# A change to a kernel

A Trainium2 kernel in Tile. Each change is traced through the code before it is run; then its result is given, and at the end why.

## The inputs

From the reference program:

~~~python
D_MODEL = 1024
BATCH = 1
SEQ = 1024
DEPTH = 1
DEC_BATCH = 8
DEC_SEQ = 8
PAST_LEN = 4096
PAGE_SIZE = 128
N_HEADS = 16
N_KV_HEADS = 4
HEAD_DIM = 64
Q_PER_KV = N_HEADS // N_KV_HEADS
ATTN_WIDTH = N_HEADS * HEAD_DIM
KV_WIDTH = N_KV_HEADS * HEAD_DIM
WINDOW = 128
BLOCK = 128
SSM_WIDTH = D_MODEL // 2
SSM_GROUP = 16
SSM_GROUPS = SSM_WIDTH // SSM_GROUP
SSM_STATE = 64
DT_MIN = 1e-3
DT_MAX = 1e-1
D_FF = 2816
IN_WIDTH = ATTN_WIDTH + 2 * KV_WIDTH + SSM_WIDTH + 2 * D_MODEL
SPLIT_POINTS = (
    ATTN_WIDTH,
    ATTN_WIDTH + KV_WIDTH,
    ATTN_WIDTH + 2 * KV_WIDTH,
    ATTN_WIDTH + 2 * KV_WIDTH + SSM_WIDTH,
    ATTN_WIDTH + 2 * KV_WIDTH + SSM_WIDTH + D_MODEL,
)
RMS_EPS = 1e-6
NEG_BIG = -1e30
kernel_name = 'hybrid_swa_sink_s5_macaron_step'
~~~

The reference program's inputs, by name, type and shape:

~~~text
x_prompt: float32 [1, 1024, 1024]
x_sample: float32 [8, 8, 1024]
cache_k_win: float32 [1, 8, 128, 4, 64]
cache_v_win: float32 [1, 8, 128, 4, 64]
state_ssm_re: float32 [1, 8, 32, 64]
state_ssm_im: float32 [1, 8, 32, 64]
ffn_a_norm: float32 [1, 1024]
ffn_a_gate: float32 [1, 1024, 2816]
ffn_a_up: float32 [1, 1024, 2816]
ffn_a_down: float32 [1, 2816, 1024]
mix_norm: float32 [1, 1024]
w_in: float32 [1, 1024, 4096]
attn_sinks: float32 [1, 16]
ssm_lambda_re: float32 [1, 32, 64]
ssm_lambda_im: float32 [1, 32, 64]
ssm_log_dt: float32 [1, 32]
ssm_b_re: float32 [1, 32, 64, 16]
ssm_b_im: float32 [1, 32, 64, 16]
ssm_c_re: float32 [1, 32, 16, 64]
ssm_c_im: float32 [1, 32, 16, 64]
ssm_d: float32 [1, 512]
glu_a: float32 [1, 512, 1024]
glu_b: float32 [1, 512, 1024]
w_out: float32 [1, 1024, 1024]
ffn_b_norm: float32 [1, 1024]
ffn_b_gate: float32 [1, 1024, 2816]
ffn_b_up: float32 [1, 1024, 2816]
ffn_b_down: float32 [1, 2816, 1024]
final_norm: float32 [1024]
~~~

## The kernel

This version passes the check below. Parts that the changes do not touch are left out, as marked.

~~~python
import math
from contextlib import ExitStack
import concourse.bass as bass
import concourse.tile as tile
from concourse import mybir
F32 = mybir.dt.float32
F32R = mybir.dt.float32r
AF = mybir.ActivationFunctionType
OP = mybir.AluOpType
D = 1024
KC = 8
QC = 272
# ... lines 13 to 15 left out
NFF = 22
# ... lines 17 to 55 left out
class Kern:
    def __init__(s, ctx, tc, a, o):
# ... lines 58 to 61 left out
        s.psum = E(tc.tile_pool(name="psum", bufs=1, space=bass.MemoryType.PSUM))
# ... lines 63 to 67 left out
        s.side = None
# ... lines 69 to 71 left out
    def bank(s, tag, name):
        return s.psum.tile([128, 512], F32, tag=tag, bufs={"d": 3, "a": 2, "b": 2, "m": 1}[tag], name=name)
# ... lines 74 to 79 left out
    def small(s, shape, name, bufs=1):
# ... lines 81 to 86 left out
    def mm3(s, ps, ops, every=8, more=False):
# ... lines 88 to 96 left out
        for _ in range(n):
# ... lines 98 to 127 left out
    def spread(s, c, r, ph):
        ps = s.bank("m", f"rbc{ph}_{c}")
# ... lines 130 to 184 left out
    def start(s, g):
# ... lines 186 to 231 left out
        def bc(sub, e):
            i0 = T0[sub, e]
            ps = s.bank("m", f"rbp{sub}{e}")
# ... lines 235 to 279 left out
        ps = [s.bank(t, f"xtr0_{k}") for k, t in enumerate("mdddaabb")]
# ... lines 281 to 291 left out
        p4 = [s.bank(t, f"xtr3_{h}") for h, t in enumerate("dddb")]
# ... lines 293 to 295 left out
        def tr1(k):
            b = bt[k] = s.bank("d", f"xtr5_{k}")
# ... lines 298 to 378 left out
        def before(p, k):
            for f in todo.get((p, k), ()):
                f()
        for _ in s.plain("a", w, hid, before):
            pass
        for _ in prep:
# ... lines 385 to 401 left out
    def norm_steps(s, c, ph, g, raw=None):
# ... lines 403 to 405 left out
        def one():
            ps = s.bank("m", f"ssp{ph}_{c}")
# ... lines 408 to 437 left out
    def plain(s, ph, w, hid, before=None):
        TE = s.nc.tensor
        p = 0
        for sub in range(2):
            for j in range(2):
                for e in range(2):
                    pg, pu = (s.bank("ab"[p % 2], f"{x}c{ph}{j}_{sub}{e}") for x in "gu")
                    for k in range(KC):
# ... lines 446 to 450 left out
                        if before:
                            before(p, k)
# ... lines 453 to 463 left out
    def plain_unit(s, ph):
        w, wr, hid = {}, {}, {}
        class U:
# ... lines 467 to 486 left out
            def main(u):
                u.more(1)
                def before(p, k):
                    if p == 0 and k in (4, 5, 6, 7):
                        u.split(1, ("gate", "up")[k % 2], k // 2 - 2)
                yield from s.plain(ph, w, hid, before)
        return U()
    def g_stage(s, ph):
        nc = s.nc
        V, A, P = nc.vector, nc.scalar, nc.gpsimd
        units = [[(j, 0), (j, 1)] for j in range(2, NFF)]
        N = len(units)
# ... lines 499 to 505 left out
        def load(n):
            if n >= N:
                return
            j = units[n][0][0]
# ... lines 510 to 554 left out
        def p1(n, e):
            j, sub = units[n][e]
            x = s.bank("ab"[n % 2], f"X{ph}{j}_{sub}")
# ... lines 558 to 562 left out
        def p6(n, e):
            j, sub = units[n][e]
# ... lines 565 to 569 left out
        def p5(n, e):
            j, sub = units[n][e]
            d = st[n, e]
            d["V"] = s.bank("d", f"V{ph}{j}_{sub}")
            yield from prod(d["V"], n, "s1", sub, "t1", False)
            yield
        def p2(n, e):
            j, sub = units[n][e]
            d = st[n, e]
            y = s.bank("d", f"Y{ph}{j}_{sub}")
# ... lines 580 to 583 left out
        def p7(n, e):
            j, sub = units[n][e]
# ... lines 586 to 590 left out
        def p4(n, e):
            j, sub = units[n][e]
            d = st[n, e]
            yield from prod(d["X"], n, "a22", sub, "t4", True)
            V.tensor_mul(d["h1"], d["h1"], d["X"][:, :QC])
            yield
        def p3(n, e):
            j, sub = units[n][e]
            d = st[n, e]
            yield from prod(d["V"], n, "s4", sub, "b22", True)
            V.tensor_add(d["u"], d["u"], d["V"][:, :QC])
            A.activation(d["u"], d["u"], AF.Silu)
            V.tensor_mul(d["h2"], d["h2"], d["u"])
            o = sub * HC
            nc.gpsimd.dma_start(s.hd[j, :, o:o + HC], hid[j][:, o:o + HC])
            yield
        class U:
            long = True
            def load(u):
                load(0)
            def prep(u):
                for i in range(-1, LEAD):
                    for f in tasks(i):
                        f()
                        yield
            def main(u):
                s.hop_live = True
                for i, (kind, n) in enumerate(steps):
                    if kind == "P1":
                        load(n + 1)
                    es = range(len(units[n]))
                    if kind in ("P1", "P6", "P5"):
                        parts = [{"P1": p1, "P6": p6, "P5": p5}[kind](n, e) for e in es]
                    elif kind == "P27":
                        parts = [p2(n, 0), p7(n, 0)] + ([p7(n, 1), p2(n, 1)] if len(es) > 1 else [])
                    else:
                        parts = [f(n, e) for e in es for f in (p4, p3)]
                    fs = tasks(i + LEAD)
                    total = 2 * len(parts)
                    done = 0
                    for p in parts:
                        for _ in p:
                            done += 1
                            while fs and len(fs) > (total - done) * 2:
                                fs.pop(0)()
                            if fs:
                                fs.pop(0)()
                            yield None if n < N - 1 else "load" if kind in ("P1", "P6") or i < len(steps) - 3 else "open"
                    for f in fs:
                        f()
                s.hop = {}
        return U()
    def need_h(s, c):
        if s.hready < c + 1:
            s.makeh(c)
    def d_unit(s, ph, js, last=None):
        nc = s.nc
        stt = {}
        class U:
            st = stt
            def load(u):
                st = u.st
                for j in js:
                    r = s.B([128, D], f"rdown{ph}{j}", F32)
                    nc.sync.dma_start(r, s.a[f"ffn_{ph}_down"][0, j * 128:(j + 1) * 128, :])
                    st[j] = r
                    r = s.B([128, T], f"rhid{ph}{j}", F32)
                    nc.sync.dma_start(r, s.hd[j])
                    s.hid[j] = r
                if js[0] == 0:
                    s.need_x(0)
            def prep(u):
                st = u.st
                eng = s.nc.vector
                for j in js:
                    hi, lo = s.B([128, T], f"hidh{ph}{j}"), s.B([128, T], f"hidl{ph}{j}")
                    s.split(s.hid[j], hi, lo, eng)
                    s.hid[j] = hi, lo
                    yield
                    s.wsplit(st, j, [128, D], f"dn{ph}{j}", eng)
                    yield
            def one(u, m, c):
# ... lines 673 to 679 stand in the diff
                nc.vector.scalar_tensor_tensor(xs, ps[:, :n], 0.5, xs, op0=OP.mult, op1=OP.add)
            def main(u):
                if last is None:
                    order = [(0, 0), (0, 1), (1, 0), (1, 1), (0, 2), (1, 2)] + [(m, c) for m in range(2, KC) for c in range(3)]
                    for i, (m, c) in enumerate(order):
                        yield from u.one(m, c)
                        if i % 2:
                            yield
                    return
                for c in range(3):
                    for m in range(KC):
                        yield from u.one(m, c)
                        s.sq_add(c, m, last[0])
                        yield
                    s.sq_flush()
                    s.pending += s.norm_steps(c, *last)
        return U()
    def last_unit(s, ph, js):
        nc = s.nc
        V, A, TE = nc.vector, nc.scalar, nc.tensor
        u = s.d_unit(ph, js)
        st = u.st
        xt, rs = {}, {}
        def main():
            rs["g"] = s.B([128, D], "gfin", F32)
            nc.sync.dma_start(rs["g"], s.a["final_norm"].unsqueeze(0).to_broadcast([128, D]))
            def trans(i):
                o, m = i * 128, 128 if i < 8 else 64
                xt[i] = s.B([128, D], f"xf{i}", F32)
                for hf in range(2):
                    ps = s.bank("ab"[hf], f"xft{i}_{hf}")
                    for q in range(4):
                        TE.transpose(ps[:m, q * 128:(q + 1) * 128], s.x[hf * 4 + q][:, o:o + m], s.id)
                    A.activation(xt[i][:m, hf * 512:(hf + 1) * 512], ps[:m], AF.Copy)
            trans(0)
            yield
            for i in range(9):
                o, m = i * 128, 128 if i < 8 else 64
                if i < 8:
                    trans(i + 1)
                x = xt[i]
                two = s.small([128, 2], "ssq2", 2)
                for hf in range(2):
                    sl = slice(hf * 512, hf * 512 + 512)
                    ps = s.bank("d", f"psl{i}_{hf}")
                    yield from s.mm3(ps[:m], [(s.hid[j][0][:, o:o + m], s.hid[j][1][:, o:o + m], st[j][0][:, sl], st[j][1][:, sl]) for j in js])
                    V.scalar_tensor_tensor(x[:m, sl], ps[:m], 0.5, x[:m, sl], op0=OP.mult, op1=OP.add)
                    jk = s.sm([128, 512], f"jk{i}_{hf}")
                    A.activation(jk[:m], x[:m, sl], AF.Square, accum_out=two[:m, hf:hf + 1])
                    if hf == 0 and i:
                        out(i - 1)
                    if hf:
                        rstd(i, m, two)
                    yield
            out(8)
        def rstd(i, m, two):
            ms, rs[i] = s.small([128, 1], "msf", 2), s.small([128, 1], "rf", 2)
            V.tensor_add(ms[:m], two[:m, 0:1], two[:m, 1:2])
            V.tensor_scalar(ms[:m], ms[:m], 1.0 / D, 1e-6, op0=OP.mult, op1=OP.add)
            nc.gpsimd.tensor_tensor(rs[i][:m], ms[:m], s.mhalf[:m, 0:1], op=OP.pow)
        def out(i):
            o, m = i * 128, 128 if i < 8 else 64
            x = xt[i]
            dst = s.o[0][0, o:o + 128, :] if i < 8 else s.o[1].rearrange("b t d -> (b t) d")
            for hf in range(2):
                sl = slice(hf * 512, hf * 512 + 512)
                V.scalar_tensor_tensor(x[:m, sl], x[:m, sl], rs[i][:m], rs["g"][:m, sl], op0=OP.mult, op1=OP.mult)
                (nc.sync, nc.scalar)[hf].dma_start(dst[:, sl], x[:m, sl])
        u.main = main
        return u
    def ssm_setup(s):
        nc, a = s.nc, s.a
        V, A = nc.vector, nc.scalar
        s.tab1, s.tab2, s.tab3 = s.dr([NG, 128, 320], "tab1"), s.dr([NG, 128, 256], "tab2"), s.dr([NG, 128, 256], "tab3")
        kpad = s.dr([16, NG, 256], "kpad")
        prm, ae, inp = s.B([128, 34, 32], "prm", F32), s.B([128, T], "ae", F32), s.B([128, 2, 512], "ssmin", F32)
        s.keep = s.small([128, 3, 32], "keep")
        free = list(range(34))
        def P():
            return prm[:, free.pop(0), :]
        lam = s.sm([32, 2, 128], "lam")
        for i, n in enumerate(("ssm_lambda_re", "ssm_lambda_im")):
            for h in range(2):
                nc.gpsimd.dma_start(lam[:, i, h * 64:(h + 1) * 64], a[n][0])
        ldt = P()
        nc.gpsimd.dma_start(ldt, a["ssm_log_dt"].to_broadcast([128, NG]))
        dT = s.small([16, NG], "dT")
        with nc.allow_non_contiguous_dma(reason="one value per channel"):
            nc.gpsimd.dma_start(dT, a["ssm_d"][0].rearrange("(g c) -> c g", c=16))
        def load_part(q):
            t = inp[:, q % 2, :]
            g0 = 4 * q
            for dst, hf, n in ((0, 0, "ssm_b_re"), (0, 1, "ssm_b_im"), (64, 0, "ssm_b_im"), (64, 1, "ssm_b_re")):
                nc.gpsimd.dma_start(t[hf * 64:(hf + 1) * 64, dst:dst + 64].rearrange("n (g c) -> n g c", g=4),
                                  a[n][0, g0:g0 + 4].rearrange("g n c -> n g c"))
            for dst, n in ((128, "ssm_c_re"), (192, "ssm_c_im"), (256, "ssm_c_im"), (320, "ssm_c_re")):
                nc.gpsimd.dma_start(t[0:64, dst:dst + 64], a[n][0, g0:g0 + 4].rearrange("g c n -> (g c) n"))
        load_part(0)
        load_part(1)
        z = s.sm([16, 512], "zero")
        nc.gpsimd.memset(z, 0.0)
# ... lines 781 to 787 stand in the diff
        V.tensor_copy(lr, ps[:, 0:32])
        V.tensor_copy(li, ps[:, 32:64])
        yield
        e, c, p0 = P(), P(), P()
        V.memset(e, EULER)
        def exp(out, x):
            nc.gpsimd.tensor_tensor(p0, e, x, op=OP.pow)
            V.scalar_tensor_tensor(c, x, ECORR, p0, op0=OP.mult, op1=OP.mult)
            V.tensor_add(out, p0, c)
        nc.gpsimd.tensor_tensor(p0, e, ldt, op=OP.pow)
        for _ in range(4):
            yield
        V.scalar_tensor_tensor(c, ldt, ECORR, p0, op0=OP.mult, op1=OP.mult)
        V.tensor_add(dt, p0, c)
        ld = P()
        V.tensor_mul(ld, lr, dt)
        V.tensor_mul(ang, li, dt)
        p1 = P()
        nc.gpsimd.tensor_tensor(p1, e, ld, op=OP.pow)
        yield
        def turns(x):
            k, kc, r = P(), P(), P()
            V.tensor_scalar(k, x, 1.0 / PI2, MAG, op0=OP.mult, op1=OP.add)
            V.tensor_scalar(kc, k, MAG, C14, op0=OP.subtract, op1=OP.mult)
            V.tensor_sub(r, x, kc)
            V.tensor_scalar(k, k, MAG, PI2 - C14, op0=OP.subtract, op1=OP.mult)
            return r, k
        r, k = turns(ang)
        yield
        V.tensor_sub(r, r, k)
        V.tensor_scalar(r, r, PIC, -PIC, op0=OP.min, op1=OP.max)
        hf, z, s2, c2, sn, cs = P(), P(), P(), P(), P(), P()
        V.tensor_scalar(hf, r, 0.5, None, op0=OP.mult)
        V.tensor_mul(z, hf, hf)
        yield
        for out, co in ((s2, SINP), (c2, COSP)):
            V.tensor_scalar(out, z, co[-1], None, op0=OP.mult)
            for q in co[-2::-1]:
                V.scalar_tensor_tensor(out, out, q, z, op0=OP.add, op1=OP.mult)
            yield
        V.scalar_tensor_tensor(s2, s2, 1.0, hf, op0=OP.add, op1=OP.mult)
        V.tensor_scalar(c2, c2, 1.0, None, op0=OP.add)
        V.scalar_tensor_tensor(sn, s2, 2.0, c2, op0=OP.mult, op1=OP.mult)
        V.tensor_mul(cs, s2, s2)
        yield
        t8, rhi, rlo = P(), P(), P()
        V.tensor_scalar(t8, ang, 8.0, None, op0=OP.mult)
        p8, q8 = turns(t8)
        yield
        V.tensor_scalar(rhi, p8, M14, None, op0=OP.add)
        V.tensor_scalar(rhi, rhi, M14, None, op0=OP.subtract)
        V.tensor_sub(rlo, p8, rhi)
        V.tensor_sub(rlo, rlo, q8)
        yield
        V.scalar_tensor_tensor(c, ld, ECORR, p1, op0=OP.mult, op1=OP.mult)
        V.tensor_add(mg, p1, c)
        V.tensor_scalar(cs, cs, -2.0, 1.0, op0=OP.mult, op1=OP.add)
        AR, AI = ae[:, 0:288].rearrange("p (t g) -> p t g", t=9), ae[:, 288:576].rearrange("p (t g) -> p t g", t=9)
        ER, EI = ae[:, 576:832].rearrange("p (t g) -> p t g", t=8), ae[:, 832:1088].rearrange("p (t g) -> p t g", t=8)
        V.memset(AR[:, 0, :], 1.0)
        V.memset(AI[:, 0, :], 0.0)
        V.tensor_mul(AR[:, 1, :], mg, cs)
        V.tensor_mul(AI[:, 1, :], mg, sn)
        yield
        m2, m4 = P(), P()
        V.tensor_mul(m2, mg, mg)
        V.tensor_mul(m4, m2, m2)
        V.tensor_mul(s.keep[:, 0, :], m4, m4)
        yield
        den, rd, nr, fr, fi, t1, t2 = hf, z, s2, c2, sn, cs, ang
        ar, ai = AR[:, 1, :], AI[:, 1, :]
        V.tensor_mul(t1, lr, lr)
        V.tensor_mul(t2, li, li)
        V.tensor_add(den, t1, t2)
        V.reciprocal(rd, den)
        V.tensor_scalar(nr, ar, 1.0, None, op0=OP.subtract)
        yield
        V.tensor_mul(t1, nr, lr)
        V.tensor_mul(t2, ai, li)
        V.tensor_add(t1, t1, t2)
        V.tensor_mul(fr, t1, rd)
        yield
        V.tensor_mul(t1, ai, lr)
        V.tensor_mul(t2, nr, li)
        V.tensor_sub(t1, t1, t2)
        V.tensor_mul(fi, t1, rd)
        yield
        def bc(x, n):
            return x.unsqueeze(1).to_broadcast([128, n, 32])
        def cmul(outr, outi, xr, xi, yr, yi, n, name):
            w = s.sm([128, 2, n, 32], name)
            u, v = w[:, 0], w[:, 1]
            V.tensor_mul(u, xr, bc(yr, n))
            V.tensor_mul(v, xi, bc(yi, n))
            V.tensor_sub(outr, u, v)
            V.tensor_mul(u, xr, bc(yi, n))
            V.tensor_mul(v, xi, bc(yr, n))
            V.tensor_add(outi, u, v)
        for m in (1, 2, 4):
            cmul(AR[:, m + 1:2 * m + 1, :], AI[:, m + 1:2 * m + 1, :], AR[:, 1:m + 1, :], AI[:, 1:m + 1, :], AR[:, m, :], AI[:, m, :], m, f"pw{m}")
            yield
        cmul(ER, EI, AR[:, 0:8, :], AI[:, 0:8, :], fr, fi, 8, "pwe")
        yield
        sg, ns = s.sgn, s.c1[:, C_NS:C_NS + 1]
        V.tensor_copy(s.keep[:, 1, :], AR[:, 8, :])
        V.tensor_scalar(s.keep[:, 2, :], AI[:, 8, :], sg, None, op0=OP.mult)
        V.tensor_scalar(EI, EI, sg, None, op0=OP.mult)
        V.tensor_scalar(AR, AR, ns, None, op0=OP.mult)
        V.tensor_scalar(AI, AI, -1.0, None, op0=OP.mult)
        yield
        io = s.c1[:, C_IO:C_IO + 128]
        for q in range(8):
            g0 = 4 * q
            it = inp[:, q % 2, :]
            gs = slice(g0, g0 + 4)
            def coef(x, lo, hi):
                n = hi - lo
# ... lines 905 to 911 stand in the diff
            bst, bsw, cc, csw = it[:, 0:64], it[:, 64:128], it[:, 384:448], it[:, 448:512]
            S, W = s.sm([128, 4, 8, 16], f"S{q}"), s.sm([128, 4, 8, 16], f"W{q}")
            V.tensor_mul(S, coef(ER, 0, 8), chan(bst, 8))
            yield
            V.tensor_mul(W, coef(EI, 0, 8), chan(bsw, 8))
            yield
# ... lines 918 to 924 stand in the diff
            A.activation(vl, pv.rearrange("p (g x) -> p g x", g=4), AF.Copy)
            nc.gpsimd.dma_start(s.tab1[gs, :, 0:128].rearrange("g p x -> p g x"), vl)
            nc.gpsimd.dma_start(s.tab1[gs, :, 128:192].rearrange("g p x -> p g x"), vl[:, :, 0:64])
            yield
            C, W = s.sm([128, 4, 9, 16], f"C{q}"), s.sm([128, 4, 9, 16], f"W2{q}")
            V.tensor_mul(C, coef(AR, 0, 9), chan(cc, 9))
            yield
            V.tensor_mul(W, coef(AI, 0, 9), chan(csw, 9))
            yield
            V.tensor_add(C, C, W)
# ... lines 935 to 941 stand in the diff
            A.activation(ks, pk[:16].rearrange("p (g x) -> p g x", g=4), AF.Copy)
            dg = s.small([16, 4, 16], "dg", 2)
            V.tensor_mul(dg, s.id[0:16, 0:16].unsqueeze(1).to_broadcast([16, 4, 16]), dT[:, gs].unsqueeze(2).to_broadcast([16, 4, 16]))
            yield
            V.tensor_add(ks[:, :, 0:16], ks[:, :, 0:16], dg)
            nc.gpsimd.dma_start(kpad[:, gs, 128:256], ks)
            yield
            C2, W = s.sm([128, 4, 8, 16], f"D{q}"), s.sm([128, 4, 8, 16], f"W3{q}")
            V.tensor_mul(C2, coef(AI, 1, 9), chan(cc, 8))
            yield
            V.tensor_mul(W, coef(AR, 1, 9), chan(csw, 8))
            yield
            V.tensor_sub(C2, C2, W)
            nc.gpsimd.dma_start(s.tab2[gs, :, 0:128].rearrange("g p x -> p g x"), C2.rearrange("p g t c -> p g (t c)"))
            yield
            if q + 2 < 8:
                load_part(q + 2)
            ph, kk = s.sm([128, 4, 128], f"ph{q}"), s.sm([128, 4, 128], f"kk{q}")
            kc = s.sm([128, 4, 128], f"kc{q}")
            iob = io.unsqueeze(1).to_broadcast([128, 4, 128])
            lo = s.sm([128, 4, 128], f"lo{q}")
            V.tensor_mul(ph, iob, rhi[:, gs].unsqueeze(2).to_broadcast([128, 4, 128]))
            V.tensor_mul(lo, iob, rlo[:, gs].unsqueeze(2).to_broadcast([128, 4, 128]))
            yield
            V.tensor_add(kk, ph, lo)
            V.tensor_scalar(kk, kk, 1.0 / PI2, MAG, op0=OP.mult, op1=OP.add)
            yield
            V.tensor_scalar(kc, kk, MAG, C14, op0=OP.subtract, op1=OP.mult)
            V.tensor_scalar(kk, kk, MAG, PI2 - C14, op0=OP.subtract, op1=OP.mult)
            yield
            V.tensor_sub(ph, ph, kc)
            V.tensor_sub(lo, lo, kk)
            yield
            V.tensor_add(ph, ph, lo)
            V.tensor_scalar(ph, ph, PIC, -PIC, op0=OP.min, op1=OP.max)
            yield
            A.activation(kk, ph, AF.Sin, scale=0.5)
            A.activation(kk, kk, AF.Square)
            A.activation(ph, ph, AF.Sin, scale=ns)
            yield
            V.tensor_scalar(kk, kk, -2.0, 1.0, op0=OP.mult, op1=OP.add)
            nc.gpsimd.dma_start(s.tab3[gs, :, 0:128].rearrange("g p x -> p g x"), kk)
            nc.gpsimd.dma_start(s.tab3[gs, :, 128:256].rearrange("g p x -> p g x"), ph)
            yield
        for r in range(8):
            nc.gpsimd.dma_start(s.tab2[:, r * 16:(r + 1) * 16, 128:256].rearrange("g c x -> c g x"), kpad[:, :, 16 + 16 * r:144 + 16 * r])
        yield
    def load_u(s):
        s.U = []
        for j in range(4):
            u = s.B([128, 8, 136], f"U{j}", F32)
            for r in range(8):
                s.nc.sync.dma_start(u[r * 16:(r + 1) * 16], s.ud[j * 128:(j + 1) * 128, 7 - r, :].rearrange("(g c) b -> c g b", c=16))
            s.U.append(u)
    def state_load(s):
        nc, a = s.nc, s.a
        s.hz = s.B([128, T], "hz", F32)
        z = s.hz[:, 0:288].rearrange("p (g b) -> p g b", b=9)
        w = s.hz[:, 288:544].rearrange("p (g b) -> p g b", b=8)
        nc.gpsimd.memset(z[:, :, 8], 0.0)
        h = s.sm([128, 4, 128], "h0")
        for i in range(4):
            r, m = divmod(i, 2)
            for k in range(2):
                n = "ssm_re" if (k ^ r) == 0 else "ssm_im"
                nc.sync.dma_start(h[:, i, k * 64:(k + 1) * 64], a["state_" + n][0, 4 * m:4 * m + 4].rearrange("b g n -> (b g) n"))
        s.h0r = h, z, w
    def state_in(s):
        nc = s.nc
        h, z, w = s.h0r
        ps = s.bank("m", "h0T")
        for i in range(4):
            nc.tensor.transpose(ps[:, i * 128:(i + 1) * 128], h[:, i, :], s.id)
        nc.scalar.activation(z[:, :, 0:8], ps[:, 0:256].rearrange("p (b g) -> p g b", g=NG), AF.Copy)
        nc.scalar.activation(w, ps[:, 256:512].rearrange("p (b g) -> p g b", g=NG), AF.Copy)
        s.h0z, s.h0w = z, w
        s.vend = s.hz[:, 544:800].rearrange("p (g b) -> p g b", b=8)
        s.fend = s.hz[:, 800:864].rearrange("p (i g) -> p i g", i=2)
        yield
    def tab_load(s, i):
# ... lines 1022 to 1026 left out
    def ssm_core(s):
# ... lines 1028 to 1034 left out
        def front(i):
            g, n = batches[i]
            t1, _, t3 = tabs[i]
            pv, pw = s.bank("a", f"sv{i}"), s.bank("b", f"sw{i}")
            for j in range(n):
                nc.tensor.matmul(pv[:, j * 136:(j + 1) * 136], t1[:, j, 0:128], u(g + j), start=True, stop=True)
# ... lines 1041 to 1043 left out
            v3 = pv[:, 0:n * 136].rearrange("p (g b) -> p g b", b=136)
# ... lines 1045 to 1065 left out
        def back(i):
# ... lines 1067 to 1069 left out
            py = s.bank("m", f"sy_{i}")
# ... lines 1071 to 1080 left out
        for _ in range(10):
# ... lines 1082 to 1094 left out
    def state_out(s):
# ... lines 1096 to 1098 left out
        ps = s.bank("m", "endp")
# ... lines 1100 to 1115 left out
        ps = s.bank("m", "ends_p")
# ... lines 1117 to 1124 left out
    def u_unit(s, ms):
        nc = s.nc
        st = {}
        class U:
# ... lines 1129 to 1135 left out
            def main(u):
                ur = {}
                for c, (o, n) in ((c, CH[c]) for c in CP):
# ... lines 1139 to 1142 left out
                    for m in ms:
                        ps = s.bank("d", f"psu_{m}_{c}")
# ... lines 1145 to 1161 left out
    def kv_unit(s):
        nc = s.nc
        st = {}
        class U:
# ... lines 1166 to 1174 left out
            def main(u):
                for i in range(9):
                    o, m = i * 128, 128 if i < 8 else 64
                    ps = s.bank("d", f"pskv{i}")
# ... lines 1179 to 1192 left out
    def col_unit(s, col, name, evac, end=None):
        st = {}
        class U:
# ... lines 1196 to 1200 left out
            def main(u):
                for c, (o, n) in ((c, CH[c]) for c in CP):
                    ps = s.bank("d", f"ps{name}_{c}")
# ... lines 1204 to 1241 left out
    def attn_init(s):
# ... lines 1243 to 1260 left out
        s.pa = s.pb = s.pc = s.pd = None
# ... lines 1262 to 1273 left out
    def attn_period(s, g):
# ... lines 1275 to 1277 left out
        for hf in range(2):
            ps = s.bank("b", f"kT{g}_{hf}")
# ... lines 1280 to 1285 left out
        for i in range(8):
# ... lines 1287 to 1290 left out
            for pair in range(2):
                ps = s.bank("a", f"S{g}_{i}_{pair}")
# ... lines 1293 to 1320 left out
    def attn_turn(s):
        s.attn_fin()
        if s.pb:
            s.pb[0]()
            s.pc, s.pb = s.pb, None
# ... lines 1326 to 1333 left out
    def attn_pv(s):
        p = s.pc
        if p:
# ... lines 1337 to 1339 left out
            s.pc, s.pd = None, p[2]
# ... lines 1341 to 1344 left out
    def attn_late(s, g, i, sm):
# ... lines 1346 to 1348 left out
        def trans():
            for kb in range(2 if i else 1):
                ps = s.bank("b", f"PT{g}_{i}_{kb}")
# ... lines 1352 to 1359 left out
        def pv():
            ps = s.bank("m", f"O{g}_{i}")
# ... lines 1362 to 1384 left out
        return trans, pv, fin
    def attn_finish(s):
        for _ in range(3):
# ... lines 1388 to 1407 left out
    def attn_sample(s):
# ... lines 1409 to 1413 left out
        at = s.sm([128, 8, 8, 8], "sat")
        sel = s.c2[:, M_SEL:M_SEL + 64]
        pm = s.c1[:, C_PM:C_PM + 2]
        def ktr(b):
            ps = s.bank("b", f"kcT{b}")
# ... lines 1419 to 1422 left out
        def score(b):
            ps = s.bank("a", f"SS{b}")
# ... lines 1425 to 1441 left out
        def ptr(b):
            p = P[b][0]
            ps = s.bank("b", f"sPT{b}")
# ... lines 1445 to 1449 left out
        def pv(b):
            ps = s.bank("a", f"sO{b}")
# ... lines 1452 to 1459 left out
        def place(b):
            acc = s.bank("m", f"sacc{b}")
            TE.matmul(acc[:, 0:64], Z[b][:, 0:128], sel, start=True, stop=True)
            A.activation(at[:, b], acc[:, 0:64].rearrange("p (f t) -> p f t", f=8), AF.Copy)
        ps = s.bank("b", "knT")
# ... lines 1465 to 1469 left out
        for n in range(8 + 4):
# ... lines 1471 to 1479 left out
            if 0 <= n - 2 < 8:
                pv(n - 2)
# ... lines 1482 to 1486 left out
        s.sat = at
# ... lines 1488 to 1506 left out
    def glu_unit(s, m):
# ... lines 1508 to 1510 left out
        class U:
# ... lines 1512 to 1524 left out
            def main(u):
# ... lines 1526 to 1529 left out
                for c in CQ:
                    o, n = CH[c]
                    pb, pa = s.bank("b", f"glb{m}_{c}"), s.bank("a", f"gla{m}_{c}")
# ... lines 1533 to 1560 left out
    def wo_unit(s, ms, last=None):
        nc = s.nc
        st = {}
        class U:
# ... lines 1565 to 1571 left out
            def main(u):
                for c in CQ:
                    o, n = CH[c]
                    for m in ms:
                        ps = s.bank("d", f"pso{m}_{c}")
# ... lines 1577 to 1586 left out
    def tick(s):
        s.np += s.poprate
        while s.np >= 1.0:
            s.np -= 1.0
            s.pop()
        if s.side is not None:
            s.acc += s.rate
            while s.acc >= 1.0:
                s.acc -= 1.0
                if next(s.side, "end") == "end":
                    s.side = None
                    break
    def drain_side(s):
        if s.side is not None:
            for _ in s.side:
                pass
            s.side = None
    def run_units(s, units):
        units = list(units)
        N = len(units)
        loaded = set()
        def load(i):
            if i < N and i not in loaded:
                loaded.add(i)
                units[i].load()
        for i, u in enumerate(units):
            free = not getattr(u, "long", False)
            p = None
            for step, tok in enumerate(u.main()):
                free = free or tok == "open"
                if tok == "load":
                    load(i + 1)
                if free:
                    if p is None:
                        load(i + 1)
                        if not any(getattr(v, "long", False) for v in units[i:i + 2]):
                            load(i + 2)
                        p = units[i + 1].prep() if i + 1 < N else iter(())
                    elif step >= 2:
                        next(p, None)
                s.tick()
            for _ in p:
                pass
            if hasattr(u, "end"):
                u.end()
    def ffn_units(s, ph, last):
        s.hid = {}
        cuts = (0, 2, 5, 8, 11, 14, 17, 19, 22)
        out = [s.g_stage(ph)]
        if ph == "b":
            out.insert(0, s.plain_unit(ph))
        js = [tuple(range(a, b)) for a, b in zip(cuts, cuts[1:])]
        out += [s.d_unit(ph, j) for j in js[:-1]]
        out.append(s.d_unit(ph, js[-1], last) if last else s.last_unit(ph, js[-1]))
        return out
def at(u, before=None, after=None):
    if before:
        main = u.main
        def run():
            before()
            yield from main()
        u.main = run
    if after:
        u.end = after
    return u
def body(ctx, tc, a, o):
    s = Kern(ctx, tc, a, o)
    s.consts()
    s.ud, s.xd, s.kvd = s.dr([512, 8, 136], "ud"), s.dr([KC, 128, T], "xd"), s.dr([T, 512], "kvd")
    s.tsd, s.m1d = s.dr([KC, 128, T], "tsd"), s.dr([KC, 128, T], "m1d")
    s.hd = s.dr([NFF, 128, T], "hd")
    s.hready = 0
    s.x, s.mh = {}, {}
    def makeh(c):
        while s.hready < c + 1:
            s.pop()
    s.makeh = makeh
    def side(gen, rate, lead=0.0):
        def f():
            s.drain_side()
            s.side, s.rate, s.acc = gen(), rate, -lead
            if lead:
# ... lines 1669 to 1675 stand in the diff
        s.drain_side()
    at(units[-1], before=mix_begin)
    def mix_first():
        s.poprate = 2.0
    units += [at(s.u_unit((0, 1)), before=mix_first), s.u_unit((2, 3)), at(s.kv_unit(), before=side(s.ssm_core, 1.1))]
    gs = [s.gs_unit(m) for m in range(KC)]
    units += gs[:3]
    q = [s.q_unit(f) for f in range(KC)]
    ga = [s.ga_unit(f) for f in range(KC)]
    def attn_begin():
        s.drain_side()
        s.attn_init()
        s.attn_load(0)
    at(q[0], before=attn_begin)
    units += q[:2]
    for g in range(4):
        def period(g=g):
            if g < 3:
                yield from s.attn_period(g)
                return
            yield from s.attn_finish()
            yield from s.attn_sample()
            s.y_load()
            yield from s.attn_period(3)
            yield from s.attn_finish()
            yield from s.y_split()
        blk = [ga[2 * g], ga[2 * g + 1]] + (q[2 * g + 2:2 * g + 4] if g < 3 else gs[3:])
        at(blk[0], before=side(period, 0.8 if g < 3 else 1.3))
        units += blk
    def merge_begin():
        s.drain_side()
    glu = [s.glu_unit(m) for m in range(KC)]
    at(glu[0], before=merge_begin)
    at(glu[6], before=s.x_reload)
    units += glu
    units += [s.wo_unit((m,)) for m in range(5)]
    units.append(s.wo_unit((5, 6, 7), s.normed))
    units += s.ffn_units("b", None)
    s.start(units[0])
    s.run_units(units)
    s.flush()
_INS = ['x_prompt', 'x_sample', 'cache_k_win', 'cache_v_win', 'state_ssm_re', 'state_ssm_im',
        'ffn_a_norm', 'ffn_a_gate', 'ffn_a_up', 'ffn_a_down', 'mix_norm', 'w_in', 'attn_sinks',
        'ssm_lambda_re', 'ssm_lambda_im', 'ssm_log_dt', 'ssm_b_re', 'ssm_b_im', 'ssm_c_re', 'ssm_c_im',
        'ssm_d', 'glu_a', 'glu_b', 'w_out', 'ffn_b_norm', 'ffn_b_gate', 'ffn_b_up', 'ffn_b_down', 'final_norm']
_OUTS = [(1, 1024, 1024), (8, 8, 1024), (1, 1, 128, 4, 64), (1, 1, 128, 4, 64), (1, 8, 128, 4, 64), (1, 8, 128, 4, 64),
         (1, 1, 32, 64), (1, 1, 32, 64), (1, 8, 32, 64), (1, 8, 32, 64)]
def kernel(**inputs):
    import numpy as _np
    import concourse.bacc as _bacc
    from concourse.bass_utils import run_bass_kernel_spmd as _run
    nc = _bacc.Bacc("TRN2", target_bir_lowering=False, num_devices=1)
    c1, c2 = constants()
    arrays, args, outs = {}, {}, []
    for name, v in [(n, inputs[n]) for n in _INS] + [("c1", c1), ("c2", c2)]:
        v = _np.ascontiguousarray(v)
        arrays[f"in_{name}_dram"] = v
        args[name] = nc.dram_tensor(f"in_{name}_dram", v.shape, mybir.dt.from_np(v.dtype), kind="ExternalInput").ap()
    for i, shape in enumerate(_OUTS):
        outs.append(nc.dram_tensor(f"out_{i}_dram", shape, F32, kind="ExternalOutput").ap())
    with tile.TileContext(nc) as tc, ExitStack() as ctx:
        body(ctx, tc, args, outs)
    r = _run(nc, [arrays], core_ids=[0])
    return tuple(r.results[0][f"out_{i}_dram"] for i in range(len(_OUTS)))
~~~

## The check

Each version is built for the chip and then run in the instruction-level simulator with its race detector on. The run must end, and the outputs must be finite and agree with the reference within bounds. A version can fail by a data race, a semaphore race, a deadlock, NaN or inf, wrong values, a read of memory that it has not written, or a refusal by the build. The simulator fills memory that was never written with NaN and refuses most reads of bytes that still belong to an earlier tile. Tile gives a tile its slot at its first write; tiles of one tag take their slots in the order in which the code first writes them, while other ready work may be reordered; a deadlock over slots is found when the kernel is built.

## Change 1, to the kernel above

~~~diff
--- before.py
+++ after.py
@@ -673,7 +673,7 @@
                 st = u.st
                 o, n = CH[c]
                 u.n = getattr(u, "n", 0) + 1
-                ps = s.bank("ddadb"[u.n % 5], f"psd{ph}{js[0]}_{m}_{c}")
+                ps = s.bank("dda"[u.n % 3], f"psd{ph}{js[0]}_{m}_{c}")
                 yield from s.mm3(ps[:, :n], [(st[j][0][:, m * 128:(m + 1) * 128], st[j][1][:, m * 128:(m + 1) * 128],
                                               s.hid[j][0][:, o:o + n], s.hid[j][1][:, o:o + n]) for j in js])
                 xs = s.need_x(m)[:, o:o + n]
@@ -781,7 +781,7 @@
         for q in range(8):
             nc.gpsimd.dma_start(kpad[:, 4 * q:4 * q + 4, 0:128], z.rearrange("c (g x) -> c g x", g=4))
         yield
-        ps = s.bank("m", "lamT")
+        ps = s.bank("b", "lamT")
         for i in range(2):
             nc.tensor.transpose(ps[:, i * 32:(i + 1) * 32], lam[:, i, :], s.id[:32, :32])
         lr, li, dt, mg, ang = P(), P(), P(), P(), P()
@@ -905,7 +905,7 @@
                 return x[:, lo:hi, gs].rearrange("p t g -> p g t").unsqueeze(3).to_broadcast([128, 4, n, 16])
             def chan(x, n):
                 return x.rearrange("p (g c) -> p g c", g=4).unsqueeze(2).to_broadcast([128, 4, n, 16])
-            pc = s.bank("m", f"cT{q}")
+            pc = s.bank("b", f"cT{q}")
             for i in range(2):
                 nc.tensor.transpose(pc[:, i * 64:(i + 1) * 64], it[0:64, 128 + i * 128:256 + i * 128], s.id[:64, :64])
             A.activation(it[:, 384:512], pc[:, 0:128], AF.Copy)
@@ -918,7 +918,7 @@
             V.tensor_add(S, S, W)
             yield
             yield
-            pv = s.bank("m", f"vl{q}")
+            pv = s.bank("b", f"vl{q}")
             for g in range(4):
                 nc.tensor.transpose(pv[:, g * 128:(g + 1) * 128], S[:, g].rearrange("p s c -> p (s c)"), s.id)
             vl = s.sm([128, 4, 128], f"vls{q}")
@@ -935,7 +935,7 @@
             nc.gpsimd.dma_start(s.tab1[gs, :, 192:320].rearrange("g p x -> p g x"), C[:, :, 1:9, :].rearrange("p g t c -> p g (t c)"))
             yield
             yield
-            pk = s.bank("m", f"k{q}")
+            pk = s.bank("b", f"k{q}")
             for g in range(4):
                 nc.tensor.matmul(pk[:16, g * 128:(g + 1) * 128], S[:, g, 0, :], C[:, g, 0:8, :].rearrange("p t c -> p (t c)"), start=True, stop=True)
             ks = s.sm([16, 4, 128], f"ks{q}")
@@ -1669,7 +1669,7 @@
                 next(s.side)
         return f
     units = s.ffn_units("a", ("f", 1))
-    at(units[1], before=side(s.ssm_setup, 0.5, 12.0))
+    at(units[1], before=side(s.ssm_setup, 0.95, 12.0))
     def mix_begin():
         s.hready = 0
         s.poprate = 0.75
~~~

### Trace

1. Hunks in order.
 - `d_unit.one`: tag string "ddadb" modulo 5 becomes "dda" modulo 3. The PSUM tags are d (3 banks), a (2) and b (2); b leaves this path.
 - `lamT`: tag m (1 bank) to b (2 banks).
 - `cT{q}`: m to b.
 - `vl{q}`: m to b.
 - `k{q}`: m to b.
 - `side(s.ssm_setup, 0.5, 12.0)` to 0.95: the side generator advances faster. No shape or operand changes.

2. Is the new index legal, and do the tags fit? `u.n` starts at 1, so the tags run a, hmm-free by count: 1%3=1 gives "d", 2%3=2 gives "a", 3%3=0 gives "d", 4 gives "d", 5 gives "a". The 24th, 24%3=0, gives "d". The index stays in 0..2. The `bank` dictionary gives 3+2+2+1 = 8 banks of [128, 512] F32, 2 KiB each; the Trainium skill states 8 such banks. No new tag is created, so the total stays at 8.

3. Can `one` hold a bank too long? `ps` is written by `mm3` and read by `scalar_tensor_tensor(xs, ps[:, :n], 0.5, xs, ...)`, which ends `one`. Only one such tile is unfinished in code order at any time. In the run d, a, d, d, a, a d tile's slot comes round after three later d writes and an a slot after two, each behind a reader already in the code. The read of one PSUM operand plus one SBUF operand on the Vector engine is as before. It closes on that line.

4. `lamT`: two transposes write columns 0..63, then `V.tensor_copy(lr, ps[:, 0:32])` and `V.tensor_copy(li, ps[:, 32:64])` read them before the next `yield`. The tile's whole life lies within one side step, so no other unit's code comes between. The copies read only written columns.

5. `cT{q}`, for q = 0, 4 and 7: `pc` receives two transposes into 0:64 and 64:128, and `A.activation(it[:, 384:512], pc[:, 0:128], AF.Copy)` reads all 128 columns in the same step. The input is [64, 128], so 128 partitions are written. `vl{q}`: four transposes fill 512 columns and one activation into `vl` reads them, again before a yield. `k{q}`: four matmuls into `pk[:16]` with `start=True, stop=True`, then `A.activation(ks, pk[:16]...)`. Each group is a single matmul on disjoint columns, so a later clear of has_written bits costs nothing: the PSUM page of the Trainium skill says only bits are cleared, not data.

6. Who else writes b while the setup runs? Could a cycle form over two b slots? The setup starts `before` units[1]. The earlier `g_stage` takes "ab"[n % 2] for X, last read in `p4`'s `V.tensor_mul(d["h1"], d["h1"], d["X"][:, :QC])`; its main is exhausted before units[1].main begins, so those readers stand earlier in the code. In units[1] to the last but one, `one` no longer takes b. So b belongs to the setup alone there, three tiles per q alternating over two slots, each with its reader issued before the next tile's first write. No cycle.

7. Does the setup overrun into another b user? `mix_begin` sits before units[-1] and contains `s.drain_side()`; what remains is emitted there. Later b users (`ssm_core`, attention) start afterwards. m is only relieved: `rbc` and `ssp` keep it.

8. Could two engines meet in one bank? The tiles are separate pool slots, one bank each, and Tile orders accesses when a slot is passed on, so the PE write after the Scalar read of the same slot waits.

9. Rate 0.95: `s.acc = -lead` gives -12; the first step is taken by `next(s.side)`, then about 12/0.95, some 13 ticks, pass before the next. After that each tick adds 0.95, so at most one step per tick. Does any value depend on the rate? Yields such as `for _ in range(4): yield` only space code; `p0`, `p1` and the DRAM tables are ordered by tracked dependencies. `load_part(q + 2)` overwrites `inp[:, q % 2]` after the uses of `it` in code order.

10. SBUF rings: `S` lives from its creation until `pk`, across `W`, `vl`, `C` and `W2`. That order inside the generator is unchanged; a higher rate puts fewer foreign allocations between them. Most uses of `prm`, `ae` and `inp` come sooner relative to the `rdown`/`rhid` loads. The definitions of `sm` and `B` are left out, so exact slots cannot be counted, but for `S` the direction is towards shorter lifetimes. `ae` is first written earlier; its holder is finished earlier too.

11. Correction to step 2: the first tag is d, then a, d, d, a, as its remainders show; the opening "a" there is void. Nothing else rests on it.

12. No race, unwritten read or value change was found. The remaining doubt is a slot cycle in the unseen SBUF rings under the new interleaving. The riskiest new access is the setup's use of b straight after g_stage's X tiles; it closes on `p4`'s multiply and on each activation that empties its bank before a yield. The forecast is a pass.

Verdict before the run: it passes the check (chance of passing: 88 in 100).

### Result

The version passed the check.

## Why change 1 passed

A near version deadlocked:

~~~text
DeadlockException: Deadlock detected!
Tile k6_8316 (needed by I-8317, InstMatmult from kernel.py::940) is waiting for a slot of tag 'm' of pool 'psum' (bufs=1); all of that tag's slots are held by rbcf_0_8286.
If the tiles on a line above must be live at the same time, raise bufs= for their tag or give some of them another tag.
  line 1735, in kernel: with tile.TileContext(nc) as tc, ExitStack() as ctx:
~~~

From that version to this one:

~~~diff
--- before.py
+++ after.py
@@ -674,5 +674,5 @@
                 o, n = CH[c]
                 u.n = getattr(u, "n", 0) + 1
-                ps = s.bank("ddadb"[u.n % 5], f"psd{ph}{js[0]}_{m}_{c}")
+                ps = s.bank("dda"[u.n % 3], f"psd{ph}{js[0]}_{m}_{c}")
                 yield from s.mm3(ps[:, :n], [(st[j][0][:, m * 128:(m + 1) * 128], st[j][1][:, m * 128:(m + 1) * 128],
                                               s.hid[j][0][:, o:o + n], s.hid[j][1][:, o:o + n]) for j in js])
@@ -782,5 +782,5 @@
             nc.gpsimd.dma_start(kpad[:, 4 * q:4 * q + 4, 0:128], z.rearrange("c (g x) -> c g x", g=4))
         yield
-        ps = s.bank("m", "lamT")
+        ps = s.bank("b", "lamT")
         for i in range(2):
             nc.tensor.transpose(ps[:, i * 32:(i + 1) * 32], lam[:, i, :], s.id[:32, :32])
@@ -906,5 +906,5 @@
             def chan(x, n):
                 return x.rearrange("p (g c) -> p g c", g=4).unsqueeze(2).to_broadcast([128, 4, n, 16])
-            pc = s.bank("m", f"cT{q}")
+            pc = s.bank("b", f"cT{q}")
             for i in range(2):
                 nc.tensor.transpose(pc[:, i * 64:(i + 1) * 64], it[0:64, 128 + i * 128:256 + i * 128], s.id[:64, :64])
@@ -919,5 +919,5 @@
             yield
             yield
-            pv = s.bank("m", f"vl{q}")
+            pv = s.bank("b", f"vl{q}")
             for g in range(4):
                 nc.tensor.transpose(pv[:, g * 128:(g + 1) * 128], S[:, g].rearrange("p s c -> p (s c)"), s.id)
@@ -936,5 +936,5 @@
             yield
             yield
-            pk = s.bank("m", f"k{q}")
+            pk = s.bank("b", f"k{q}")
             for g in range(4):
                 nc.tensor.matmul(pk[:16, g * 128:(g + 1) * 128], S[:, g, 0, :], C[:, g, 0:8, :].rearrange("p t c -> p (t c)"), start=True, stop=True)
@@ -1670,8 +1670,9 @@
         return f
     units = s.ffn_units("a", ("f", 1))
-    at(units[1], before=side(s.ssm_setup, 0.74, 12.0))
+    at(units[1], before=side(s.ssm_setup, 0.95, 12.0))
     def mix_begin():
         s.hready = 0
         s.poprate = 0.75
+        s.drain_side()
     at(units[-1], before=mix_begin)
     def mix_first():
~~~

The easiest place to break is a setup bank still to be written when the norm chain of `units[-1]` starts. `spread` takes `s.bank("m", f"rbc{ph}_{c}")`, and tag m has one slot. In the near version `pk` also took m, the rate was 0.74, and `mix_begin` did not call `s.drain_side()`. The setup therefore ran on into `units[-1]`. The message shows it: `k6_8316` waits for the single m slot, held by `rbcf_0_8286`, a tile of the `("f", 1)` norm. The reader that frees it is in left-out lines; likely it stands later in the code than `k6`.

The passing version has two guards. `s.drain_side()` in `mix_begin` emits the rest of the setup before the main of `units[-1]` begins, so no setup tile stands among the f norm's tiles. `pk` now takes b, so `k6` cannot wait on an `rbc` tile at all. In the kernel before the change, `pk` took m and the drain was what protected it. The b tag with the drain removed was not run.

The deciding rule comes from the section on the check and from the message: a tile waits for a free slot of its tag, and tiles of one tag are first written in code order; it is a deadlock when the reader that frees the slot cannot run before the waiting tile is written. Within the setup, `A.activation(ks, pk[:16]...)` reads `pk` before the next `yield`.

On a chip. No chip run of this version is shown, and a pass in the simulator leaves that open.

The trace in hindsight. The pass was reached for the right cause. Step 7 decided it: `mix_begin` drains the setup before `units[-1]`, and "m is only relieved". Step 5 supplied the reader of `k{q}` before a yield.

Step 2 is false in "the tags run a", which step 11 already withdraws: 1%3=1 selects d. Step 9 is false in "about 12/0.95": `tick` needs the count to go from -12 to 1.0, so 13/0.95 = 13.7, and the second setup step falls on the 14th tick.

Step 10 rested on left-out definitions of `sm` and `B`; its claim of shorter lifetimes was a guess. The result settles that the build found no slot cycle there and that the simulator run met the check.

To carry over. When a side generator's rate or PSUM tag changes, check which tiles of that tag the next unit opens, and whether a drain emits the rest of the generator before them.
